# A change to a kernel

A Trainium2 kernel in Tile for eight cores. Each change is traced through the code before it is run; then its result is given, and at the end why.

## The inputs

From the reference program:

~~~python
D_MODEL = 1024
BATCH = 1
SEQ = 4096
DEPTH = 1
CHUNK = 64
PLE_DIM = 256
GLA_HEADS = 4
GLA_DK = 64
GLA_DV = 128
GLA_WIDTH = GLA_HEADS * GLA_DV
GLA_QK = GLA_HEADS * GLA_DK
GATE_RANK = 16
GATE_TAU = 16.0
CONV_WIDTH = 512
CONV_K = 3
D_MIX = GLA_WIDTH + CONV_WIDTH
SPLITS = [GLA_QK, GLA_QK, GLA_WIDTH, GLA_WIDTH, GATE_RANK,
          CONV_WIDTH, CONV_WIDTH, CONV_WIDTH, CONV_WIDTH]
D_IN = int(sum(SPLITS))
EPS = 1e-6
kernel_name = "hybrid_gla_shortconv_block"
_drawn_inputs = setup_float32
def setup_float32(seed: int = 0) -> dict:
    key = jax.random.key(0)
    ks = jax.random.split(key, 16)
    f32 = jnp.float32
    x = jax.random.normal(ks[0], (BATCH, SEQ, D_MODEL), f32)
    p = jax.random.normal(ks[1], (DEPTH, BATCH, SEQ, PLE_DIM), f32)
    norm_w = 1.0 + 0.02 * jax.random.normal(ks[2], (DEPTH, D_MODEL), f32)
    w_in = jax.random.normal(ks[3], (DEPTH, D_MODEL, D_IN), f32) * D_MODEL ** -0.5
    w_alpha_up = jax.random.normal(ks[4], (DEPTH, GATE_RANK, GLA_QK), f32) * GATE_RANK ** -0.5
    b_alpha = 0.5 + 0.1 * jax.random.normal(ks[5], (DEPTH, GLA_QK), f32)
    gla_norm_w = 1.0 + 0.02 * jax.random.normal(ks[6], (DEPTH, GLA_DV), f32)
    conv_w = jax.random.normal(ks[7], (DEPTH, CONV_K, CONV_WIDTH), f32) * CONV_K ** -0.5
    conv_b = 0.02 * jax.random.normal(ks[8], (DEPTH, CONV_WIDTH), f32)
    w_out = jax.random.normal(ks[9], (DEPTH, D_MIX, D_MODEL), f32) * D_MIX ** -0.5
    w_ple = jax.random.normal(ks[10], (DEPTH, PLE_DIM, D_MODEL), f32) * PLE_DIM ** -0.5
    w_ple_gate = jax.random.normal(ks[11], (DEPTH, D_MODEL, D_MODEL), f32) * D_MODEL ** -0.5
    b_ple_gate = 0.02 * jax.random.normal(ks[12], (DEPTH, D_MODEL), f32)
    final_norm_w = 1.0 + 0.02 * jax.random.normal(ks[13], (D_MODEL,), f32)
    return {"x": x, "p": p, "norm_w": norm_w, "w_in": w_in, "w_alpha_up": w_alpha_up,
            "b_alpha": b_alpha, "gla_norm_w": gla_norm_w, "conv_w": conv_w, "conv_b": conv_b,
            "w_out": w_out, "w_ple": w_ple, "w_ple_gate": w_ple_gate, "b_ple_gate": b_ple_gate,
            "final_norm_w": final_norm_w}
def setup_float32(seed=0):
    import zlib
    import numpy as np
    out = dict(_drawn_inputs(seed))
    spreads = {}
    factors = {'norm_w': 2.899,
     'b_alpha': 3.218,
     'gla_norm_w': 178.832,
     'conv_b': 67.267,
     'b_ple_gate': 200.0,
     'final_norm_w': 20.592,
     'w_ple_gate': 30.256,
     'p': 7.363,
     'w_ple': 7.373}
    for name, (base, spread) in spreads.items():
        noise = np.random.default_rng([zlib.crc32(name.encode()), seed]).standard_normal(out[name].shape)
        drawn = base * np.exp(spread * noise) if base else spread * noise
        out[name] = __import__('jax').numpy.asarray(drawn.astype(out[name].dtype))
    for name, factor in factors.items():
        out[name] = (out[name] * factor).astype(out[name].dtype)
    return out
def setup_inputs():
    return {k: jnp.asarray(v).astype(jnp.bfloat16) for k, v in setup_float32(0).items()}
~~~

## The kernel

This version passes the check below.

~~~python
from contextlib import ExitStack
import ml_dtypes
import numpy as np
import concourse.bass as bass
import concourse.tile as tile
from concourse import mybir
from concourse.masks import make_identity
from concourse.libnrt import (
    TRN2_NUM_CORES_PER_NODE,
    PhysicalAddress,
    get_dma_mask_from_physical,
    logical_to_physical_core_id,
)
BF = mybir.dt.bfloat16
F32 = mybir.dt.float32
ALU = mybir.AluOpType
ACTF = mybir.ActivationFunctionType
AX = mybir.AxisListType
ET = mybir.EngineType
ALLC = ("core_a", "core_b", "hbm")
GROUPS = [list(range(8))]
EPS = 1e-6
T = 512
NT = 4
D = 1024
NK = 8
NODE = TRN2_NUM_CORES_PER_NODE
def input_shard_spec():
    return {
        "x": (None, ALLC, None),
        "p": (None, None, ALLC, None),
    }
def _tables():
    c = np.zeros((128, 130), np.float32)
    tp = np.arange(128)[:, None]
    t = np.arange(128)[None, :]
    c[:, 0:128] = ((tp > t) & (tp // 64 == t // 64)) / 16.0
    c[:, 128:130] = (np.arange(128)[:, None] // 64 == np.arange(2)[None, :]) / 16.0
    m = np.zeros((8, 16), np.float32)
    for r in range(8):
        m[r, :r] = 1.0
        if r:
            m[r, 8 + r - 1] = 1.0
    return c.astype(ml_dtypes.bfloat16), m
def _route(logical, node_parity):
    src = logical_to_physical_core_id(logical % NODE, node_parity, trn_type="TRN2")
    dst = logical_to_physical_core_id(logical % NODE // 8 * 8, node_parity, trn_type="TRN2")
    return src, dst, get_dma_mask_from_physical(src, dst)
def kernel(tc, ins, outs):
    nc = tc.nc
    out = outs[0]
    x_d = ins["x"][0].rearrange("(t p) d -> p t d", p=128)
    p_d = ins["p"][0][0].rearrange("(t p) d -> p t d", p=128)
    w_in = ins["w_in"][0].rearrange("(k p) c -> p k c", p=128)
    w_out = ins["w_out"][0].rearrange("(k p) c -> p k c", p=128)
    w_gate = ins["w_ple_gate"][0].rearrange("(k p) c -> p k c", p=128)
    w_ple = ins["w_ple"][0].rearrange("(k p) c -> p k c", p=128)
    out_v = out[0].rearrange("(r t p) d -> t p r d", r=8, p=128)
    ctab, mtab = _tables()
    c_dram = nc.inline_tensor(ctab, name="consts")
    m_dram = nc.inline_tensor(mtab, name="rankmask")
    pid = nc.partition_id(engines=[ET.SP])
    same = all(_route(lg, 0) == _route(lg, 1) for lg in range(NODE))
    n_arms = NODE if same else 4 * NODE
    with ExitStack() as es:
        wp = es.enter_context(tc.tile_pool(name="wp", bufs=1))
        sp = es.enter_context(tc.tile_pool(name="sp", bufs=1))
        hp = es.enter_context(tc.tile_pool(name="hp", bufs=3))
        pm = es.enter_context(tc.tile_pool(name="pm", bufs=4, space=bass.MemoryType.PSUM))
        pt = es.enter_context(tc.tile_pool(name="pt", bufs=2, space=bass.MemoryType.PSUM))
        pa = es.enter_context(tc.tile_pool(name="pa", bufs=2, space=bass.MemoryType.PSUM))
        early = ExitStack()
        ep = early.enter_context(tc.tile_pool(name="ep", bufs=1))
        rp = early.enter_context(tc.tile_pool(name="rp", bufs=2))
        first = ExitStack()
        xp = first.enter_context(tc.tile_pool(name="xp", bufs=1))
        def mm_bank():
            return pm.tile([128, 512], F32, name="mm")
        def aux_bank():
            return pa.tile([128, 512], F32, name="aux")
        def tr_bank():
            return pt.tile([128, NK, 128], BF, name="tr")
        xs = [sp.tile([128, D], BF, name=f"x{t}") for t in range(NT)]
        nc.sync.dma_start(out=xs[0][:], in_=x_d[:, 0, :])
        nwr = ep.tile([8, 128], BF, name="nwr")
        nc.scalar.dma_start(out=nwr[:], in_=ins["norm_w"][0].rearrange("(k p) -> k p", p=128))
        ident_t = sp.tile([128, 128], BF, name="ident")
        make_identity(nc, ident_t[:])
        cst = sp.tile([128, 130], BF, name="cst")
        ident, utri, ends = ident_t[:], cst[:, 0:128], cst[:, 128:130]
        def wload(name, src, n=512, k=NK, pool=ep):
            t_ = pool.tile([128, k, n], BF, name=name)
            nc.sync.dma_start(out=t_[:], in_=src)
            return t_
        wka = xp.tile([128, NK, 272], BF, name="wka")
        nc.sync.dma_start(out=wka[:, :, 0:256], in_=w_in[:, :, 256:512])
        nc.sync.dma_start(out=wka[:, :, 256:272], in_=w_in[:, :, 1536:1552])
        nc.sync.dma_start(out=xs[1][:], in_=x_d[:, 1, :])
        nc.sync.dma_start(out=xs[2][:], in_=x_d[:, 2, :])
        nc.sync.dma_start(out=xs[3][:], in_=x_d[:, 3, :])
        wv = wload("wv", w_in[:, :, 512:1024])
        nc.sync.dma_start(out=cst[:], in_=c_dram[:, :])
        wal = sp.tile([32, 256], BF, name="wal")
        nc.sync.dma_start(out=wal[0:16, :], in_=ins["w_alpha_up"][0])
        nc.sync.dma_start(out=wal[16:17, :], in_=ins["b_alpha"][:, :])
        vrow = ep.tile([17, 128], BF, name="vrow")
        nc.sync.dma_start(out=vrow[0:12, :], in_=ins["conv_w"][0].rearrange("j (c p) -> (j c) p", p=128))
        nc.sync.dma_start(out=vrow[12:16, :], in_=ins["conv_b"][0].rearrange("(c p) -> c p", p=128))
        nc.sync.dma_start(out=vrow[16:17, :], in_=ins["gla_norm_w"][:, :])
        w_cc = wload("w_cc", w_in[:, :, 2064:2576])
        w_cu = wload("w_cu", w_in[:, :, 2576:3088])
        w_q = wload("w_q", w_in[:, :, 0:256], 256)
        w_g = wload("w_g", w_in[:, :, 1024:1536])
        msk = sp.tile([128, 16], F32, name="msk")
        nc.sync.dma_start(out=msk[:], in_=m_dram[bass.ds(pid, 1), :].to_broadcast([128, 16]))
        w_cb = wload("w_cb", w_in[:, :, 1552:2064])
        w_gc = wload("w_gc", w_in[:, :, 3088:3600])
        pin = sp.tile([128, NT, 256], BF, name="pin")
        nc.sync.dma_start(out=pin[:], in_=p_d)
        wpl = wload("wpl", w_ple[:, :, :], 1024, 2, pool=wp)
        wo = [wload(f"wo{h}", w_out[:, :, h * 512:(h + 1) * 512], pool=wp) for h in range(2)]
        wg = [wload(f"wg{h}", w_gate[:, :, h * 512:(h + 1) * 512], pool=wp) for h in range(2)]
        bg = sp.tile([128, D], BF, name="bg")
        nc.sync.dma_start(out=bg[:], in_=ins["b_ple_gate"][:, :].to_broadcast([128, D]))
        fw = sp.tile([128, D], BF, name="fw")
        nc.sync.dma_start(out=fw[:], in_=ins["final_norm_w"].rearrange("(o d) -> o d", o=1).to_broadcast([128, D]))
        ones1 = sp.tile([1, 128], BF, name="ones1")
        nc.vector.memset(ones1[:], 1.0)
        zeros = xp.tile([128, 512], BF, name="zeros")
        nc.vector.memset(zeros[:], 0.0)
        onesq = xp.tile([128, 128], BF, name="onesq")
        nc.gpsimd.memset(onesq[:], 1.0)
        nc.gpsimd.tensor_scalar(fw[:], fw[:], float(D) ** 0.5, None, ALU.mult)
        mhalf = sp.tile([128, 8], F32, name="mhalf")
        nc.gpsimd.memset(mhalf[:], -0.5)
        onesf = sp.tile([128, 8], F32, name="onesf")
        nc.vector.memset(onesf[:], 1.0)
        aT = ep.tile([32, T], BF, name="aT")
        nc.vector.memset(aT[:], 1.0)
        cf = sp.tile([128, 2, 8], F32, name="cf")
        nc.vector.memset(cf[:], 0.0)
        def rstd(dst, ss, n, scale, pool=None):
            tmp = (pool or rp).tile([128, 8], F32, name="rs_tmp")
            nc.gpsimd.tensor_scalar(tmp[:, :n], ss, scale, EPS, ALU.mult, ALU.add)
            nc.gpsimd.tensor_tensor(dst, tmp[:, :n], mhalf[:, :n], ALU.pow)
        ms = es.enter_context(tc.manual_schedule(engines={ET.PE}))
        def keep_warm(n):
            for _ in range(n):
                nc.tensor.matmul(mm_bank()[:], zeros[:, 0:128], zeros[:], start=True, stop=True)
        xT = xp.tile([128, NK, T], BF, name="xT")
        nT = ep.tile([128, NK, T], BF, name="nT")
        nw = sp.tile([128, 8], F32, name="nw")
        rr = [sp.tile([128, 1], F32, name=f"rr{t}") for t in range(NT)]
        dhi = xp.tile([128, T], BF, name="dhi")
        dlo = xp.tile([128, T], BF, name="dlo")
        def nw_tr():
            nwp = tr_bank()
            nc.tensor.transpose(nwp[:, 0, 0:8], nwr[:], ident[0:8, 0:8])
            nc.vector.tensor_copy(nw[:], nwp[:, 0, 0:8])
        def x_tr(t):
            for half in range(2):
                ksl = slice(4 * half, 4 * half + 4)
                ps = tr_bank()
                for k in range(4 * half, 4 * half + 4):
                    nc.tensor.transpose(ps[:, k, :], xs[t][:, k * 128:(k + 1) * 128], ident)
                nc.vector.tensor_tensor(
                    xT[:, ksl, t * 128:(t + 1) * 128], ps[:, ksl, :],
                    nw[:, ksl].unsqueeze(2).to_broadcast([128, 4, 128]), ALU.mult)
            junk = rp.tile([128, D], BF, name="junk")
            ss = rp.tile([128, 1], F32, name="ss")
            nc.scalar.activation(junk[:], xs[t][:], ACTF.Square, accum_out=ss[:])
            rstd(rr[t][:], ss[:], 1, 1.0 / D)
            dsl = slice(t * 128, (t + 1) * 128)
            nc.gpsimd.tensor_scalar(dhi[:, dsl], ident, rr[t][:], None, ALU.mult)
            nc.vector.scalar_tensor_tensor(dlo[:, dsl], ident, rr[t][:], dhi[:, dsl], ALU.mult, ALU.subtract)
        def norm_T():
            rb = mm_bank()
            nc.tensor.matmul(rb[:], onesq[:], dhi[:], start=True, stop=False)
            nc.tensor.matmul(rb[:], onesq[:], dlo[:], start=False, stop=True)
            for t in range(NT):
                nc.vector.tensor_tensor(
                    nT[:, :, t * 128:(t + 1) * 128], xT[:, :, t * 128:(t + 1) * 128],
                    rb[:, t * 128:(t + 1) * 128].unsqueeze(1).to_broadcast([128, NK, 128]), ALU.mult)
        k_sb = [ep.tile([128, 272], BF, name=f"ka{t}") for t in range(NT)]
        v_sb = [ep.tile([128, 512], BF, name=f"v{t}") for t in range(NT)]
        def ka(t):
            ps = mm_bank()
            for k in range(NK):
                nc.tensor.matmul(ps[:, :272], xT[:, k, t * 128:(t + 1) * 128], wka[:, k, :],
                                 start=(k == 0), stop=(k == NK - 1))
            nc.scalar.activation(k_sb[t][:], ps[:, :272], ACTF.Identity, scale=rr[t][:])
        def a_tr():
            aps = tr_bank()
            for t in range(NT):
                nc.tensor.transpose(aps[0:16, t, :], k_sb[t][:, 256:272], ident)
            nc.vector.tensor_copy(aT[0:16, :].rearrange("p (a b) -> p a b", a=NT), aps[0:16, 0:NT, :])
        vec = sp.tile([128, 17], F32, name="vec")
        def vec_tr():
            vec_ps = tr_bank()
            nc.tensor.transpose(vec_ps[:, 0, 0:17], vrow[:], ident[0:17, 0:17])
            nc.vector.tensor_copy(vec[:], vec_ps[:, 0, 0:17])
        def vv(t):
            ps = mm_bank()
            for k in range(NK):
                nc.tensor.matmul(ps[:], xT[:, k, t * 128:(t + 1) * 128], wv[:, k, :],
                                 start=(k == 0), stop=(k == NK - 1))
            nc.vector.tensor_scalar(v_sb[t][:], ps[:], rr[t][:], None, ALU.mult)
        keep_warm(5)
        nw_tr()
        x_tr(0)
        x_tr(1)
        keep_warm(3)
        ka(0)
        x_tr(2)
        ka(1)
        x_tr(3)
        ka(2)
        ka(3)
        ls = ep.tile([128, NT, 256], BF, name="ls")
        kd = ep.tile([128, NT, 256], BF, name="kd")
        def gates(u):
            zp = aux_bank()
            for i in range(2):
                t = 2 * u + i
                nc.tensor.matmul(zp[:, i * 256:i * 256 + 256], aT[0:17, t * 128:(t + 1) * 128], wal[0:17, :],
                                 start=True, stop=True)
            e = rp.tile([128, 512], F32, name="e")
            nc.scalar.activation(e[:], zp[:], ACTF.Abs)
            nc.scalar.activation(e[:], e[:], ACTF.Exp, scale=-1.0)
            nc.scalar.activation(e[:], e[:], ACTF.Ln, bias=1.0)
            nc.vector.scalar_tensor_tensor(ls[:, 2 * u:2 * u + 2, :].rearrange("p a b -> p (a b)"), zp[:], 0.0, e[:],
                                           ALU.min, ALU.subtract)
        def suffix(u):
            sfx = aux_bank()
            for i in range(2):
                nc.tensor.matmul(sfx[:, i * 256:i * 256 + 256], utri, ls[:, 2 * u + i, :], start=True, stop=True)
            ex = rp.tile([128, 2, 256], BF, name="ex")
            nc.scalar.activation(ex[:].rearrange("p a b -> p (a b)"), sfx[:], ACTF.Exp)
            for i in range(2):
                t = 2 * u + i
                nc.vector.tensor_tensor(kd[:, t, :], k_sb[t][:, 0:256], ex[:, i, :], ALU.mult)
        vv(0)
        a_tr()
        norm_T()
        vv(1)
        gates(0)
        gates(1)
        vec_tr()
        vv(2)
        vv(3)
        first.close()
        qp = early.enter_context(tc.tile_pool(name="qp", bufs=1, reuse_waits="tile"))
        def proj(w, j):
            ps = mm_bank()
            for k in range(NK):
                nc.tensor.matmul(ps[:], w[:, k, j * 128:(j + 1) * 128], nT[:, k, :], start=(k == 0), stop=(k == NK - 1))
            return ps
        us = [ep.tile([128, T + 2], BF, name=f"u{j}") for j in range(4)]
        for j in range(4):
            nc.vector.memset(us[j][:, 0:2], 0.0)
        t1 = ep.tile([128, 4, T], BF, name="t1")
        tails = sp.tile([128, 8], BF, name="tails")
        cc_sb = {}
        def conv_c(j):
            pcc = proj(w_cc, j)
            cc_sb[j] = rp.tile([128, T], BF, name="cc_sb")
            nc.scalar.copy(cc_sb[j][:], pcc[:])
        def conv_u(j):
            pcu = proj(w_cu, j)
            nc.vector.tensor_tensor(us[j][:, 2:T + 2], pcu[:], cc_sb[j][:], ALU.mult)
            nc.vector.tensor_copy(tails[:, 2 * j:2 * j + 2], us[j][:, T:T + 2])
        def conv_taps(j):
            nc.vector.tensor_scalar(t1[:, j], us[j][:, 0:T], vec[:, j:j + 1], vec[:, 12 + j:13 + j], ALU.mult, ALU.add)
            for k in range(1, 3):
                nc.vector.scalar_tensor_tensor(t1[:, j], us[j][:, k:T + k], vec[:, 4 * k + j:4 * k + j + 1], t1[:, j],
                                               ALU.mult, ALU.add)
        suffix(0)
        conv_c(0)
        suffix(1)
        lg_ps = aux_bank()
        for t in range(NT):
            for pr in range(2):
                nc.tensor.matmul(lg_ps[:, pr * 8 + 2 * t:pr * 8 + 2 * t + 2],
                                 ls[:, t, pr * 128:(pr + 1) * 128], ends, start=True, stop=True)
        lg = sp.tile([128, 2, 8], F32, name="lg")
        nc.vector.tensor_copy(lg[:], lg_ps[:, 0:16].rearrange("p (a b) -> p a b", a=2))
        gam = sp.tile([128, 2, 8], F32, name="gam")
        nc.scalar.activation(gam[:], lg[:], ACTF.Exp)
        clg = sp.tile([128, 2, 8], F32, name="clg")
        for pr in range(2):
            nc.vector.tensor_tensor_scan(clg[:, pr, :], onesf[:], lg[:, pr, :], 0.0, ALU.mult, ALU.add)
        cgam = sp.tile([128, 2, 8], F32, name="cgam")
        nc.scalar.activation(cgam[:], clg[:], ACTF.Exp)
        conv_u(0)
        L = qp.tile([128, 8, 2, 128], F32, name="L")
        pay = sp.tile([128, 258], F32, name="pay")
        def states(g):
            ds = [aux_bank()[:].rearrange("p (c a b) -> p c a b", c=2, a=2) for _ in range(2)]
            for i in range(2):
                t = 2 * g + i
                for h in range(4):
                    o, pr = 64 * (h % 2), h // 2
                    for odd in range(2):
                        b = 64 * odd
                        nc.tensor.matmul(ds[odd][o:o + 64, i, pr, :], kd[b:b + 64, t, h * 64:(h + 1) * 64],
                                         v_sb[t][b:b + 64, h * 128:(h + 1) * 128], start=True, stop=True)
            for c in range(4 * g, 4 * g + 4):
                src = ds[c % 2][:, c // 2 % 2]
                if c == 0:
                    nc.vector.tensor_copy(L[:, 0], src)
                else:
                    for pr in range(2):
                        nc.vector.scalar_tensor_tensor(L[:, c, pr], L[:, c - 1, pr], gam[:, pr, c:c + 1],
                                                       src[:, pr], ALU.mult, ALU.add)
        states(0)
        conv_c(1)
        states(1)
        conv_u(1)
        conv_c(2)
        nc.vector.tensor_copy(pay[:, 0:256], L[:, 7].rearrange("p a b -> p (a b)"))
        nc.vector.tensor_copy(pay[:, 256:258].unsqueeze(2), clg[:, :, 7:8])
        gath = qp.tile([128, 8, 258], F32, name="gath")
        with tc.collective(replica_groups=GROUPS, shared_outs=[gath[:]], sems=1) as cc:
            cc.remote_dma_broadcast_einops(gath[:], pay[:], remote_sem=cc.sems[0], repeat="R p f -> S p R f")
            cc.wait_inc(cc.sems[0], 16, acquire=[gath[:]])
        conv_u(2)
        conv_c(3)
        conv_taps(0)
        conv_taps(1)
        conv_u(3)
        tg = sp.tile([128, 8, 8], BF, name="tg")
        with tc.collective(replica_groups=GROUPS, shared_outs=[tg[:]], sems=1) as cc:
            cc.remote_dma_broadcast_einops(tg[:], tails[:], remote_sem=cc.sems[0], repeat="R p f -> S p R f")
            cc.wait_inc(cc.sems[0], 16, acquire=[tg[:]])
        qT = ep.tile([128, 2, T], BF, name="qT")
        for j in range(2):
            ps = proj(w_q, j)
            nc.scalar.mul(qT[:, j, :], ps[:], 0.125)
        tot = gath[:, :, 256:258].rearrange("p r a -> p a r")
        mlg = sp.tile([128, 2, 8], F32, name="mlg")
        mb = msk[:, 0:8].unsqueeze(1).to_broadcast([128, 2, 8])
        nc.vector.tensor_tensor(mlg[:], tot, mb, ALU.mult)
        for i in range(6, -1, -1):
            nc.vector.tensor_tensor(cf[:, :, i:i + 1], cf[:, :, i + 1:i + 2], mlg[:, :, i + 1:i + 2], ALU.add)
        ecf = sp.tile([128, 2, 8], F32, name="ecf")
        nc.scalar.activation(ecf[:], cf[:], ACTF.Exp)
        nc.vector.tensor_tensor(ecf[:], ecf[:], mb, ALU.mult)
        sgT = ep.tile([128, 4, T], BF, name="sgT")
        for j in range(4):
            ps = proj(w_g, j)
            nc.scalar.activation(sgT[:, j, :], ps[:], ACTF.Silu)
        Sin = qp.tile([128, 2, 128], F32, name="Sin")
        for pr in range(2):
            nc.vector.tensor_scalar(Sin[:, pr], gath[:, 0, pr * 128:(pr + 1) * 128], ecf[:, pr, 0:1], None, ALU.mult)
            for j in range(1, 7):
                nc.vector.scalar_tensor_tensor(Sin[:, pr], gath[:, j, pr * 128:(pr + 1) * 128], ecf[:, pr, j:j + 1],
                                               Sin[:, pr], ALU.mult, ALU.add)
        S = qp.tile([128, 8, 2, 128], BF, name="S")
        for c in range(8):
            for pr in range(2):
                nc.vector.scalar_tensor_tensor(S[:, c, pr], Sin[:, pr], cgam[:, pr, c:c + 1], L[:, c, pr],
                                               ALU.mult, ALU.add)
        conv_taps(2)
        conv_taps(3)
        hsel = ep.tile([128, 8, 8], F32, name="hsel")
        nc.vector.tensor_tensor(hsel[:], tg[:].rearrange("p r f -> p f r"),
                                msk[:, 8:16].unsqueeze(1).to_broadcast([128, 8, 8]), ALU.mult)
        halo = sp.tile([128, 8], F32, name="halo")
        nc.vector.tensor_reduce(halo[:], hsel[:], AX.X, ALU.add)
        hv = halo[:].rearrange("p (c k) -> p c k", k=2)
        fix = sp.tile([128, 4, 2], F32, name="fix")
        nc.vector.tensor_tensor(fix[:], hv, vec[:, 0:4].unsqueeze(2).to_broadcast([128, 4, 2]), ALU.mult)
        fx1 = sp.tile([128, 4, 1], F32, name="fx1")
        nc.vector.tensor_tensor(fx1[:], hv[:, :, 1:2], vec[:, 4:8].unsqueeze(2), ALU.mult)
        nc.vector.tensor_tensor(fix[:, :, 0:1], fix[:, :, 0:1], fx1[:], ALU.add)
        nc.vector.tensor_tensor(t1[:, :, 0:2], t1[:, :, 0:2], fix[:], ALU.add)
        yT = sp.tile([128, 8, T], BF, name="yT")
        def conv_out(j):
            pcb = proj(w_cb, j)
            m = rp.tile([128, T], BF, name="m")
            nc.vector.tensor_tensor(m[:], pcb[:], t1[:, j], ALU.mult)
            return m
        def conv_gate(j, m):
            pgc = proj(w_gc, j)
            sg = rp.tile([128, T], BF, name="sgc")
            nc.scalar.activation(sg[:], pgc[:], ACTF.Silu)
            nc.vector.tensor_tensor(yT[:, 4 + j, :], sg[:], m[:], ALU.mult)
        on_t = {}
        def gla_o(t, bank):
            o_ps = [bank() for _ in range(2)]
            for cpar in range(2):
                c = 2 * t + cpar
                for h in range(4):
                    b, pr = 64 * (h % 2), h // 2
                    nc.tensor.matmul(o_ps[h % 2][cpar * 64:cpar * 64 + 64, pr * 128:pr * 128 + 128],
                                     qT[b:b + 64, pr, c * 64:(c + 1) * 64], S[b:b + 64, c, pr, :],
                                     start=True, stop=True)
            so = rp.tile([128, 4], F32, name="so")
            for h in range(4):
                jk = rp.tile([128, 128], F32, name="jk")
                nc.scalar.activation(jk[:], o_ps[h % 2][:, h // 2 * 128:h // 2 * 128 + 128], ACTF.Square,
                                     accum_out=so[:, h:h + 1])
            ro = rp.tile([128, 4], F32, name="ro")
            rstd(ro[:], so[:], 4, 1.0 / 128)
            on = rp.tile([128, 4, 128], BF, name="on")
            for h in range(4):
                nc.vector.tensor_scalar(on[:, h, :], o_ps[h % 2][:, h // 2 * 128:h // 2 * 128 + 128],
                                        ro[:, h:h + 1], None, ALU.mult)
            on_t[t] = on
        def gla_y(t):
            tp = tr_bank()
            for h in range(4):
                nc.tensor.transpose(tp[:, h, :], on_t[t][:, h, :], ident)
            tsl = slice(t * 128, (t + 1) * 128)
            nc.vector.scalar_tensor_tensor(yT[:, 0:4, tsl], tp[:, 0:4, :], vec[:, 16:17], sgT[:, :, tsl],
                                           ALU.mult, ALU.mult)
        pT = sp.tile([128, 2, T], BF, name="pT")
        def p_tr():
            pp = pt.tile([128, 2, T], BF, name="tr")
            for t in range(NT):
                for k in range(2):
                    nc.tensor.transpose(pp[:, k, t * 128:(t + 1) * 128], pin[:, t, k * 128:(k + 1) * 128], ident)
            nc.scalar.mul(pT[:], pp[:], 0.5)
        conv_gate(0, conv_out(0))
        conv_gate(1, conv_out(1))
        gla_o(0, aux_bank)
        conv_gate(2, conv_out(2))
        gla_o(1, aux_bank)
        gla_y(0)
        conv_gate(3, conv_out(3))
        gla_o(2, aux_bank)
        gla_y(1)
        p_tr()
        gla_o(3, mm_bank)
        h_sb, hT, pls = {}, {}, {}
        def wout(t, hf):
            if hf == 0:
                h_sb[t] = hp.tile([128, D], BF, name="h_sb")
            csl = slice(hf * 512, hf * 512 + 512)
            ps = mm_bank()
            for k in range(NK):
                nc.tensor.matmul(ps[:], yT[:, k, t * 128:(t + 1) * 128], wo[hf][:, k, :],
                                 start=(k == 0), stop=(k == NK - 1))
            nc.vector.tensor_tensor(h_sb[t][:, csl], ps[:], xs[t][:, csl], ALU.add)
        def htr(t, part):
            if part == 0:
                hT[t] = hp.tile([128, NK, 128], BF, name="hT")
            tp = tr_bank()
            ksl = slice(4 * part, 4 * part + 4)
            for k in range(4 * part, 4 * part + 4):
                nc.tensor.transpose(tp[:, k, :], h_sb[t][:, k * 128:(k + 1) * 128], ident)
            nc.scalar.copy(hT[t][:, ksl, :], tp[:, ksl, :])
        def ple(t):
            pls[t] = [aux_bank() for _ in range(2)]
            for hf in range(2):
                for k in range(2):
                    nc.tensor.matmul(pls[t][hf][:], pT[:, k, t * 128:(t + 1) * 128],
                                     wpl[:, k, hf * 512:hf * 512 + 512], start=(k == 0), stop=(k == 1))
        wout(0, 0)
        wout(0, 1)
        gla_y(2)
        htr(0, 0)
        gla_y(3)
        ple(0)
        htr(0, 1)
        early.close()
        lp = es.enter_context(tc.tile_pool(name="lp", bufs=2, reuse_waits="tile"))
        every = [lp.tile([128, 7, D], BF, name=f"every{t}", bufs=1) for t in range(NT)]
        def gated(t, ps, csl, th_in, h2, hw, sf):
            n = csl.stop - csl.start
            th = lp.tile([128, 512], F32, name="th")
            nc.scalar.activation(th[:, :n], th_in if th_in is not None else ps, ACTF.Tanh, scale=0.5)
            gp = lp.tile([128, 512], BF, name="gp")
            pl = pls[t][csl.start // 512][:, csl.start % 512:csl.start % 512 + n]
            nc.vector.scalar_tensor_tensor(gp[:, :n], th[:, :n], 1.0, pl, ALU.add, ALU.mult)
            nc.vector.tensor_tensor(h2[:, csl], gp[:, :n], h_sb[t][:, csl], ALU.add)
            jf = lp.tile([128, 512], BF, name="jf")
            nc.scalar.activation(jf[:, :n], h2[:, csl], ACTF.Square, accum_out=sf)
            nc.vector.tensor_tensor(hw[:, csl], h2[:, csl], fw[:, csl], ALU.mult)
        def gate(t):
            h2 = lp.tile([128, D], BF, name="h2")
            hw = lp.tile([128, D], BF, name="hw")
            sf = lp.tile([128, 4], F32, name="sf")
            zp = [mm_bank() for _ in range(2)]
            for half in range(2):
                for hf in range(2):
                    for k in range(4 * half, 4 * half + 4):
                        nc.tensor.matmul(zp[hf][:], hT[t][:, k, :], wg[hf][:, k, :], start=(k == 0), stop=(k == NK - 1))
            for hf in range(2):
                csl = slice(hf * 512, hf * 512 + 512)
                zb = lp.tile([128, 512], F32, name="zb")
                nc.vector.tensor_tensor(zb[:], zp[hf][:], bg[:, csl], ALU.add)
                gated(t, None, csl, zb[:], h2, hw, sf[:, hf:hf + 1])
            tot = lp.tile([128, 1], F32, name="tot")
            nc.vector.tensor_scalar(tot[:], sf[:, 0:1], sf[:, 1:2], D * EPS, ALU.add, ALU.add)
            rf = lp.tile([128, 1], F32, name="rf")
            nc.gpsimd.tensor_tensor(rf[:], tot[:], mhalf[:, 0:1], ALU.pow)
            fin = lp.tile([128, D], BF, name=f"fin{t}", bufs=1)
            nc.vector.tensor_scalar(fin[:], hw[:], rf[:], None, ALU.mult)
            return fin
        def last_gate(t):
            h2 = lp.tile([128, D], BF, name="h2")
            hw = lp.tile([128, D], BF, name="hw3", bufs=1)
            sf = lp.tile([128, 4], F32, name="sf")
            zp = [mm_bank()[:, 0:256] for _ in range(4)]
            def piece(q, k0, k1):
                for k in range(k0, k1):
                    nc.tensor.matmul(zp[q], hT[t][:, k, :], wg[q // 2][:, k, q % 2 * 256:q % 2 * 256 + 256],
                                     start=False, stop=(k == NK - 1))
            for q in range(4):
                nc.tensor.matmul(zp[q], ones1[:], bg[0:1, q * 256:q * 256 + 256], start=True, stop=False)
            piece(0, 0, 4)
            piece(1, 0, 4)
            piece(0, 4, 8)
            piece(1, 4, 8)
            piece(2, 0, 8)
            piece(3, 0, 8)
            for q in range(4):
                gated(t, zp[q], slice(q * 256, q * 256 + 256), None, h2, hw, sf[:, q:q + 1])
            tot = lp.tile([128, 4], F32, name="tot4", bufs=1)
            nc.vector.tensor_scalar(tot[:, 0:1], sf[:, 0:1], sf[:, 1:2], D * EPS, ALU.add, ALU.add)
            nc.vector.tensor_scalar(tot[:, 1:2], tot[:, 0:1], sf[:, 2:3], None, ALU.add)
            nc.vector.tensor_scalar(tot[:, 2:3], tot[:, 1:2], sf[:, 3:4], None, ALU.add)
            return hw, tot
        def arrivals(ranks):
            return sum(bin(_route(r, 0)[2]).count("1") for r in ranks)
        rfs = lp.tile([128, 7], F32, name="rfs", bufs=1)
        rf3 = lp.tile([128, 1], F32, name="rf3", bufs=1)
        groups = ((1, 4, 5), (2, 3, 6, 7))
        runs = (((1, 2), (4, 6)), ((2, 4), (6, 8)))
        def far(rank):
            return int(rank in groups[1])
        with tc.collective(replica_groups=GROUPS, shared_outs=[e[:] for e in every] + [rfs[:]], sems=2 * NT) as cc:
            def p2p(arm, dst_ap, src_ap, sem):
                _, dst, mask = _route(arm.logical, arm.node_id_4 & 1)
                to = PhysicalAddress.from_phys(dst, node_id=arm.node_id_4)
                cc.remote_dma(dst_ap, src_ap, remote_sem=cc.sems[sem], pid=to.pnc, routing_id=to.rid,
                              dma_engine_mask=mask)
            def send(t, fin):
                for arm in tc.SwitchCoreId([ET.Pool, ET.SP], n=n_arms):
                    rank = arm.logical % 8
                    if rank:
                        p2p(arm, every[t][:, rank - 1, :], fin[:], 2 * t + far(rank))
                    else:
                        nc.sync.dma_start(out=out_v[t, :, 0, :], in_=fin[:])
                        if t == 0:
                            cc.wait_entry_barrier(synchronizes=[every[t][:]])
                        for i in range(2):
                            cc.wait_inc(cc.sems[2 * t + i], arrivals(groups[i]),
                                        acquire=[every[t][:, a - 1:b - 1, :] for a, b in runs[i]])
                            for a, b in runs[i]:
                                nc.sync.dma_start(out=out_v[t, :, a:b, :], in_=every[t][:, a - 1:b - 1, :])
            def last_send(t, hw, tot):
                for arm in tc.SwitchCoreId([ET.Pool], n=n_arms):
                    rank = arm.logical % 8
                    if rank:
                        for q in range(4):
                            csl = slice(q * 256, q * 256 + 256)
                            p2p(arm, every[t][:, rank - 1, csl], hw[:, csl], 2 * t + far(rank))
                nc.gpsimd.tensor_tensor(rf3[:], tot[:, 2:3], mhalf[:, 0:1], ALU.pow)
                for arm in tc.SwitchCoreId([ET.Pool, ET.SP, ET.DVE], n=n_arms):
                    rank = arm.logical % 8
                    if rank:
                        p2p(arm, rfs[:, rank - 1:rank], rf3[:], 2 * t + far(rank))
                    else:
                        nc.vector.tensor_scalar(hw[:], hw[:], rf3[:], None, ALU.mult)
                        nc.sync.dma_start(out=out_v[t, :, 0, :], in_=hw[:])
                        for i, group in enumerate(groups):
                            cc.wait_inc(cc.sems[2 * t + i], 5 * arrivals(group),
                                        acquire=[a for r in group for a in (every[t][:, r - 1, :], rfs[:, r - 1:r])])
                            for r in group:
                                nc.vector.tensor_scalar(every[t][:, r - 1, :], every[t][:, r - 1, :],
                                                        rfs[:, r - 1:r], None, ALU.mult)
                                nc.sync.dma_start(out=out_v[t, :, r, :], in_=every[t][:, r - 1, :])
            for t in range(NT - 1):
                f = gate(t)
                wout(t + 1, 0)
                send(t, f)
                wout(t + 1, 1)
                htr(t + 1, 0)
                ple(t + 1)
                htr(t + 1, 1)
            last_send(NT - 1, *last_gate(NT - 1))
~~~

## The check

Each version is built for the chip and then run in the instruction-level simulator with its race detector on. The run must end, and the outputs must be finite and agree with the reference within bounds. A version can fail by a data race, a semaphore race, a deadlock, NaN or inf, wrong values, a read of memory that it has not written, or a refusal by the build. The simulator fills memory that was never written with NaN and refuses most reads of bytes that still belong to an earlier tile. Tile gives a tile its slot at its first write; tiles of one tag take their slots in the order in which the code first writes them, while other ready work may be reordered; a deadlock over slots is found when the kernel is built.

## Change 1, to the kernel above

~~~diff
--- before.py
+++ after.py
@@ -143,7 +143,7 @@
             tmp = (pool or rp).tile([128, 8], F32, name="rs_tmp")
             nc.gpsimd.tensor_scalar(tmp[:, :n], ss, scale, EPS, ALU.mult, ALU.add)
             nc.gpsimd.tensor_tensor(dst, tmp[:, :n], mhalf[:, :n], ALU.pow)
-        ms = es.enter_context(tc.manual_schedule(engines={ET.PE}))
+        ms = es.enter_context(tc.manual_schedule(engines={ET.PE, ET.Pool}))
         def keep_warm(n):
             for _ in range(n):
                 nc.tensor.matmul(mm_bank()[:], zeros[:, 0:128], zeros[:], start=True, stop=True)
@@ -157,6 +157,14 @@
             nwp = tr_bank()
             nc.tensor.transpose(nwp[:, 0, 0:8], nwr[:], ident[0:8, 0:8])
             nc.vector.tensor_copy(nw[:], nwp[:, 0, 0:8])
+        def diags(t):
+            rh = sp.tile([128, 1], BF, name=f"rh{t}")
+            nc.gpsimd.tensor_copy(rh[:], rr[t][:])
+            rl = sp.tile([128, 1], F32, name=f"rl{t}")
+            nc.gpsimd.tensor_tensor(rl[:], rr[t][:], rh[:], ALU.subtract)
+            dsl = slice(t * 128, (t + 1) * 128)
+            nc.gpsimd.tensor_scalar(dhi[:, dsl], ident, rr[t][:], None, ALU.mult)
+            nc.gpsimd.tensor_scalar(dlo[:, dsl], ident, rl[:], None, ALU.mult)
         def x_tr(t):
             for half in range(2):
                 ksl = slice(4 * half, 4 * half + 4)
@@ -170,9 +178,8 @@
             ss = rp.tile([128, 1], F32, name="ss")
             nc.scalar.activation(junk[:], xs[t][:], ACTF.Square, accum_out=ss[:])
             rstd(rr[t][:], ss[:], 1, 1.0 / D)
-            dsl = slice(t * 128, (t + 1) * 128)
-            nc.gpsimd.tensor_scalar(dhi[:, dsl], ident, rr[t][:], None, ALU.mult)
-            nc.vector.scalar_tensor_tensor(dlo[:, dsl], ident, rr[t][:], dhi[:, dsl], ALU.mult, ALU.subtract)
+            if t == 0:
+                diags(0)
         def norm_T():
             rb = mm_bank()
             nc.tensor.matmul(rb[:], onesq[:], dhi[:], start=True, stop=False)
@@ -208,14 +215,16 @@
         keep_warm(5)
         nw_tr()
         x_tr(0)
+        keep_warm(2)
+        ka(0)
         x_tr(1)
-        keep_warm(3)
-        ka(0)
         x_tr(2)
         ka(1)
         x_tr(3)
         ka(2)
         ka(3)
+        for t in range(1, NT):
+            diags(t)
         ls = ep.tile([128, NT, 256], BF, name="ls")
         kd = ep.tile([128, NT, 256], BF, name="kd")
         def gates(u):
@@ -241,8 +250,8 @@
                 nc.vector.tensor_tensor(kd[:, t, :], k_sb[t][:, 0:256], ex[:, i, :], ALU.mult)
         vv(0)
         a_tr()
+        vv(1)
         norm_T()
-        vv(1)
         gates(0)
         gates(1)
         vec_tr()
~~~

### Trace

1. The diff, hunk by hunk.
   - `manual_schedule(engines={ET.PE})` becomes `{ET.PE, ET.Pool}`: Pool instructions now keep the order of the code from that line on.
   - New `diags(t)`: tiles `rh{t}` [128,1] BF and `rl{t}` [128,1] F32 in pool `sp`, and Pool writes of `dhi[:, dsl]` and `dlo[:, dsl]`.
   - `x_tr`: the `dhi` and `dlo` lines leave; `if t == 0: diags(0)` enters.
   - Order of calls: `keep_warm(2)`, `ka(0)` ahead of `x_tr(1)`; `diags(1..3)` after `ka(3)`.
   - `vv(1)` moves ahead of `norm_T()`.

2. Values of the new split. Before, `dhi = bf16(ident*rr)` and `dlo = bf16(ident*rr - dhi)`. Now `rh = bf16(rr)`, `rl = rr - rh` in F32, `dhi = bf16(ident*rr)`, `dlo = bf16(ident*rl)`. On the diagonal `ident` is 1, so `dhi` is the bf16 rounding of `rr`, the same as `rh` provided both go through one output conversion on the same engine. Off the diagonal both are 0. `rb = ones^T·dhi + ones^T·dlo` gives `rr` per column as before. Even one bf16 step of disagreement would cost under 1 percent. This closes.

3. Legality of the new operands. `tensor_copy` F32 to BF on Pool in SBUF is a cast. `tensor_tensor(rl, rr F32, rh BF, subtract)` mixes dtypes across inputs; the Trainium skill's GPSIMD page says the ordinary elementwise path computes in fp32, and the exact-integer form concerns integers only. `tensor_scalar(dlo, ident, rl[:], None, mult)` has a [128,1] F32 scalar pointer, the same form as the `dhi` line with `rr[t][:]`. No operand is PSUM: `ident`, `rr`, `rh`, `rl`, `dhi`, `dlo` are SBUF tiles. Shapes are [128,1] and [128,128]. Legal.

4. Who writes before each read? `rr[t]` is written by `rstd` inside `x_tr(t)`, which precedes `diags(t)` for every t: t=0 inside `x_tr(0)`, t=1..3 after `x_tr(3)`. `dhi`/`dlo` columns 0:128 come from `diags(0)`, 128:512 from the loop, all before `norm_T()`. `onesq` is memset earlier on Pool. So all 512 columns of both are written before the two matmuls read them. Closed by `for t in range(1, NT): diags(t)`.

5. Cross-core hazard on Pool: `rl` reads `rh` on the same partitions, which the same Q7 core wrote, and Tile adds semaphores anyway. `rs_tmp` to `pow` is the same form.

6. Tags. `rh{t}`, `rl{t}` are distinct names in `sp` with bufs=1, so eight tiles each have their own slot and no reuse. `sp` growth: a [128,1] tile is 2 or 4 bytes per partition; padded to 32 bytes, 8*32 = 256 bytes; if padding were 128 bytes, 1 KiB. Is the kernel near the limit? The larger sums, per partition: `wp`: wpl 4 KiB, wo 16, wg 16 = 36 KiB. `sp`: xs 8, pin 2, bg 2, fw 2, yT 8, pT 2, pay 1.01, wal 0.5, ident 0.25, cst 0.25, ones1 0.25, tg 0.125 plus smalls, near 27 KiB. `hp`: h_sb and hT at 2 KiB, 3 each = 12 KiB. `ep`: wv 8, w_cc 8, w_cu 8, w_q 4, w_g 8, w_cb 8, w_gc 8 = 52; nT 8, aT 1, k_sb 4*544 B = 2.1, v_sb 4, ls 2, kd 2, us 4.02, t1 4, qT 2, sgT 4, hsel 0.25, vrow and nwr 0.5 = 33.9; total 86 KiB. `rp` at 2 bufs: junk 4, e 4, ex 2, cc_sb 2, m 2, sgc 2, jk 1, on 2, smalls = 19 KiB. `xp`: wka 4.25, zeros 1, onesq 0.25, xT 8, dhi 1, dlo 1 = 15.5; `qp`: L 8, gath 8.06, Sin 1, S 4 = 21 KiB. Sum with `qp`: 36+27+12+86+19+21 = 201 KiB against about 208 KiB.

7. That total is about 7 KiB under the limit. The late phase: `lp` has every 4*14 = 56, th 4, gp 2, h2 4, hw 4, jf 2, zb 4, fin 6, hw3 2 plus smalls, about 84 KiB, with 36+27+12 = 75 beside it: 159 KiB. The binding phase is the one with `qp`. The smalls need care: in `sp`, nw, rr, msk, mhalf, onesf, cf, vec, lg, gam, clg, cgam, mlg, ecf, halo, fix, fx1, tails are at most 128 bytes each, about 20 tiles, below 1.5 KiB at 32-byte padding. `sp` in bytes: 8192+2048+2048+2048+8192+2048+1032+512+256+260+256+128 = 27020, plus 1.5 KiB = 28.5 KB, or 27.9 KiB. The total is near 202 KiB; growth of 256 bytes (1 KiB at most) fits. The question of H by space closes.

8. Pool manual order: can program order on Pool block for ever? Pool instructions in code order after `manual_schedule`: per t `rstd` (2 ops), `diags(0)` after `rstd(0)`, then `rstd(1..3)`, `diags(1..3)`, later the issues of the two broadcast collectives if on Pool, `rstd` in `gla_o`, the third collective's issue, `rf` pow and sends per t, and the `rf3` pow in `last_send`. Each depends on earlier code only. `diags(0)` needs `rr[0]` and `ident`. The `make_identity` and `fw` scaling ops precede the manual block. Is there a Pool instruction written before its producers in code? `rstd(rr[t])` follows the Square; `rf` follows `tot`. A chain that follows code order on both PE and Pool cannot close a cycle through data, since every edge points back in the code.

9. Slots. `rs_tmp` and `ss` have two buffers in `rp`: `ss` of t=2 waits for `rstd(0)`'s first Pool op, earlier in code. `rs_tmp` of t=2 waits for the pow of t=0. Closed. `mm` tag, 4 banks: `keep_warm(5)` takes 5, `keep_warm(2)`, `ka(0)`, `ka(1)`, `ka(2)`, `ka(3)`, `vv(0)`, `vv(1)`, then `rb`, `vv(2)`, `vv(3)`. `vv(1)`'s bank needs the one of `ka(1)` four back freed (order ka1, ka2, ka3, vv0, vv1): `ka(1)` is evacuated by ACT with `rr[1]`, written by Pool before `diags(1)`. `rb` replaces `ka(2)`'s bank, evacuated by ACT with `rr[2]`. `vv(2)` replaces `ka(3)`, and so on. No wait points forward.

10. `tr` tag with 2 banks: `nwp`, `x_tr(0)` two, `x_tr(1)` two, ... then `a_tr`'s `aps`, `vec_ps`. Released by VectorE copies or, in `x_tr`, multiplies with `nw`; the transposes behind them read `nwr`, `xs`, `k_sb` or `vrow`, all written earlier in code. `ka(0)` now sits before `x_tr(1)`: it reads `xT[:, k, 0:128]`, written by both halves of `x_tr(0)`, and `wka`, loaded earlier. Good.

11. Pool in manual order across `first.close()`: `dhi`, `dlo` live in `xp`. Their last readers are the `norm_T()` matmuls, before `first.close()`; `qp` takes that space with `reuse_waits="tile"`, so a tile of `qp` that lies on their bytes waits on those. `xT` is read by `vv(2)`, `vv(3)` and `norm_T`'s VectorE multiply, all before the close. Moving `vv(1)` stays within this range.

12. Manual order and the collectives. `cc.remote_dma_broadcast_einops` needs gath's entry and `pay`. Could Pool hold a trigger behind a wait whose increment comes later on Pool of a peer? The first collective's trigger depends on `pay`, the second on `tails`. If `wait_inc` for the first sits on Pool, each peer issues its own trigger before its own wait, so every core reaches its trigger. In `send`, the arms run on `[ET.Pool, ET.SP]`: rank 0 waits for t's arrivals, and the senders do not depend on rank 0 except through the entry barrier, whose signal is given at collective entry. Rank 0's Pool then waits, if at all, on arrivals from other ranks, which compute on independently; its `gate(t+1)` pow comes after `send(t)` on Pool, just delayed. Where the builder places these on an engine and how it accepts conditionals under a manual order is not shown; with PE manual alone, the switch does not include PE, while Pool now is.

13. Pool order inside `last_send`: Switch, `pow` to `rf3`, Switch. In code order `tot[:, 2:3]` is produced by VectorE before; the first Switch sends `hw`, also before. `hw[:]` is scaled in rank 0's arm only, where no send reads it. Correct.

14. Weighing: values, space, slots, producers and order all close. The riskiest new access is `norm_T`'s read of `dlo`, covered by `for t in range(1, NT): diags(t)` ahead of it; the residual risk is Pool under manual order meeting collectives and switches, where no printed line shows a cycle. The forecast is a pass.

Verdict before the run: it passes the check (chance of passing: 80 in 100).

### Result

The version passed the check.

## Why change 1 passed

A near version was refused by the build:

~~~text
ValueError: I-250: Engine Pool is invalid for TensorScalarPtr instruction. Must be DVE. A scalar_tensor_tensor runs only on the Vector engine (DVE), and the compiler refuses the program. Use nc.vector.scalar_tensor_tensor
~~~

From that version to this one:

~~~diff
--- before.py
+++ after.py
@@ -158,4 +158,12 @@
             nc.tensor.transpose(nwp[:, 0, 0:8], nwr[:], ident[0:8, 0:8])
             nc.vector.tensor_copy(nw[:], nwp[:, 0, 0:8])
+        def diags(t):
+            rh = sp.tile([128, 1], BF, name=f"rh{t}")
+            nc.gpsimd.tensor_copy(rh[:], rr[t][:])
+            rl = sp.tile([128, 1], F32, name=f"rl{t}")
+            nc.gpsimd.tensor_tensor(rl[:], rr[t][:], rh[:], ALU.subtract)
+            dsl = slice(t * 128, (t + 1) * 128)
+            nc.gpsimd.tensor_scalar(dhi[:, dsl], ident, rr[t][:], None, ALU.mult)
+            nc.gpsimd.tensor_scalar(dlo[:, dsl], ident, rl[:], None, ALU.mult)
         def x_tr(t):
             for half in range(2):
@@ -171,7 +179,6 @@
             nc.scalar.activation(junk[:], xs[t][:], ACTF.Square, accum_out=ss[:])
             rstd(rr[t][:], ss[:], 1, 1.0 / D)
-            dsl = slice(t * 128, (t + 1) * 128)
-            nc.gpsimd.tensor_scalar(dhi[:, dsl], ident, rr[t][:], None, ALU.mult)
-            nc.gpsimd.scalar_tensor_tensor(dlo[:, dsl], ident, rr[t][:], dhi[:, dsl], ALU.mult, ALU.subtract)
+            if t == 0:
+                diags(0)
         def norm_T():
             rb = mm_bank()
@@ -217,4 +224,6 @@
         ka(2)
         ka(3)
+        for t in range(1, NT):
+            diags(t)
         ls = ep.tile([128, NT, 256], BF, name="ls")
         kd = ep.tile([128, NT, 256], BF, name="kd")
@@ -242,6 +251,6 @@
         vv(0)
         a_tr()
+        vv(1)
         norm_T()
-        vv(1)
         gates(0)
         gates(1)
~~~

The riskiest place is the `dlo` half of the split, because the change moves its work from the Vector engine to Pool. The kernel before the change computed it with `nc.vector.scalar_tensor_tensor`, and that engine protected it.

The near version kept the same operation in `x_tr` as `nc.gpsimd.scalar_tensor_tensor(dlo[:, dsl], ident, rr[t][:], dhi[:, dsl], ...)`. The build refused it: "Engine Pool is invalid for TensorScalarPtr instruction. Must be DVE". The message prints no line, but that is the only `scalar_tensor_tensor` issued on `nc.gpsimd`. The deciding rule comes from the message.

The passing version avoids the form. `diags` rounds `rr[t]` into `rh`, subtracts to get `rl`, and writes `dlo` with `nc.gpsimd.tensor_scalar(dlo[:, dsl], ident, rl[:], None, ALU.mult)`, the form that the earlier kernel already used for `dhi` on Pool. The arithmetic holds: `ident` is 1 on the diagonal, so `dhi` carries the bf16 rounding of `rr` and `dlo` the remainder, itself rounded to bf16, and the two matmuls into `rb` add them.

Coverage holds too. `diags(0)` fills columns 0:128 and `for t in range(1, NT): diags(t)` fills 128:512, each after its `rstd` and before `norm_T()` reads them.

On a chip. No chip run of this version is shown, and a pass in the simulator leaves that open.

The trace in hindsight. The forecast was right. Step 3 decided it by going through each new Pool operand, and steps 2 and 4 settled the values and the coverage of `dhi` and `dlo`. The recount agrees: 201 KiB with `qp`, 27020 bytes for the larger `sp` tiles, and `vv(1)` reusing the `mm` bank of `ka(1)`.

Step 12 partly rested on a guess, "Rank 0's Pool then waits, if at all". By default `cc.wait_inc` executes nothing and holds no engine, so that doubt closes. The pass settles that the builder accepts Pool under the manual schedule with the switches, which step 12 left open.

To carry over. When a change moves an operation from the Vector engine to Pool, check that this instruction form is allowed there: `scalar_tensor_tensor` is refused on Pool, while `tensor_scalar` with a per-partition scalar (`mult`) and `tensor_tensor` (`subtract`) are accepted in this kernel.
